# A change to a kernel

A Trainium2 kernel in Tile. Each change is traced through the code before it is run; then its result is given, and at the end why.

## The inputs

From the reference program:

~~~python
D_MODEL = 1024
BATCH = 1
SEQ = 256
DEPTH = 2
GRID_W = 64
CTX_LEN = 256
N_MIXERS = 2
NORM_EPS = 1e-6
RW_HEAD = 64
RW_HEADS = D_MODEL // RW_HEAD
DECAY_LORA = 64
AAA_LORA = 64
GATE_LORA = 128
LNX_EPS = 64e-5
DA_HEADS = 8
DA_HEAD = D_MODEL // (2 * DA_HEADS)
QBLOCK = 128
ROPE_BASE = 10000.0
ROPE_FREQS = DA_HEAD // 4
N_GROUPS = 4
EXPERTS_PER_GROUP = 8
TOP_K_IN_GROUP = 2
D_EXPERT = D_MODEL // 4
kernel_name = 'hybrid_rwkv7_diffattn_hmoe_prefix_dit'
~~~

The reference program's inputs, by name, type and shape:

~~~text
x: float32 [1, 256, 1024]
c: float32 [1, 1024]
ctx: float32 [1, 256, 1024]
c_ctx: float32 [1024]
norm1_g: float32 [2, 1024]
norm2_g: float32 [2, 1024]
w_mod: float32 [2, 1024, 6144]
b_mod: float32 [2, 6144]
rw_mu: float32 [1, 6, 1024]
rw_w_rkv: float32 [1, 3, 1024, 1024]
rw_w0: float32 [1, 2, 1024]
rw_w1: float32 [1, 2, 1024, 64]
rw_w2: float32 [1, 2, 64, 1024]
rw_a0: float32 [1, 2, 1024]
rw_a1: float32 [1, 2, 1024, 64]
rw_a2: float32 [1, 2, 64, 1024]
rw_g1: float32 [1, 1024, 128]
rw_g2: float32 [1, 128, 1024]
rw_k_k: float32 [1, 1024]
rw_k_a: float32 [1, 1024]
rw_r_k: float32 [1, 16, 64]
rw_lnx_g: float32 [1, 1024]
rw_lnx_b: float32 [1, 1024]
rw_w_o: float32 [1, 1024, 1024]
da_w_qkv: float32 [1, 1024, 3072]
da_q_norm_g: float32 [1, 64]
da_k_norm_g: float32 [1, 64]
da_lam_q1: float32 [1, 64]
da_lam_k1: float32 [1, 64]
da_lam_q2: float32 [1, 64]
da_lam_k2: float32 [1, 64]
da_subln_g: float32 [1, 128]
da_w_o: float32 [1, 1024, 1024]
moe_router_g: float32 [2, 1024, 4]
moe_router_g_b: float32 [2, 4]
moe_router_e: float32 [2, 4, 1024, 8]
moe_router_e_b: float32 [2, 4, 8]
moe_w_gate: float32 [2, 4, 8, 1024, 256]
moe_w_up: float32 [2, 4, 8, 1024, 256]
moe_w_down: float32 [2, 4, 8, 256, 1024]
~~~

## The kernel

This version passes the check below. Parts that the changes do not touch are left out, as marked.

~~~python
import math
from contextlib import ExitStack
import numpy as np
import concourse.bass as bass
import concourse.tile as tile
from concourse import mybir
F32 = mybir.dt.float32
F32R = mybir.dt.float32r
BF16 = mybir.dt.bfloat16
I32 = mybir.dt.int32
AF = mybir.ActivationFunctionType
OP = mybir.AluOpType
AX = mybir.AxisListType
PSUM = bass.MemoryType.PSUM
P = 128
# ... lines 16 to 19 left out
CH = 64
NCH = T // CH
# ... lines 22 to 25 left out
def _vec_layout():
    names = ["n1_0", "n2_0", "n1_1", "n2_1"] + [f"mu{j}" for j in range(6)]
    names += ["w0_0", "w0_1", "a0_0", "a0_1", "k_k", "k_a", "r_k", "lnx_g", "lnx_b"]
    for i, n in enumerate(names):
# ... lines 30 to 33 left out
def _cols(v):
    return np.asarray(v).reshape(KT, P).T
def _kpack(w):
    k, n = w.shape
    return w.reshape(k // P, P, n).transpose(1, 0, 2)
def pack(inp):
    g = {k: np.asarray(v) for k, v in inp.items()}
    a = {}
    xa = np.concatenate([g["ctx"][0], g["x"][0]], axis=0)
    a["xT"] = _kpack(xa.T)
    a["cT"] = np.stack([_cols(g["c_ctx"]), _cols(g["c"][0])], axis=2)
    vec = {
        "n1_0": g["norm1_g"][0], "n2_0": g["norm2_g"][0], "n1_1": g["norm1_g"][1], "n2_1": g["norm2_g"][1],
        "w0_0": g["rw_w0"][0, 0], "w0_1": g["rw_w0"][0, 1], "a0_0": g["rw_a0"][0, 0], "a0_1": g["rw_a0"][0, 1],
        "k_k": g["rw_k_k"][0], "k_a": g["rw_k_a"][0], "r_k": g["rw_r_k"][0].reshape(-1),
# ... lines 49 to 52 left out
    a["vecs"] = np.concatenate([_cols(vec[n]) for n in _VEC_NAMES], axis=1)
    a["bmod"] = np.stack([g["b_mod"][i].reshape(48, P).T for i in range(2)], axis=1)
    a["wmod"] = g["w_mod"].reshape(2, KT, P, 3, 2048).transpose(0, 3, 1, 2, 4)
    w1 = g["rw_w1"][0].transpose(1, 0, 2).reshape(D, P)
    a1 = g["rw_a1"][0].transpose(1, 0, 2).reshape(D, P)
    a["lora1"] = np.stack([_kpack(w1), _kpack(a1), _kpack(g["rw_g1"][0])], axis=1)
    a["lora2"] = np.stack([g["rw_w2"][0].reshape(P, D), g["rw_a2"][0].reshape(P, D), g["rw_g2"][0]], axis=1)
    a["wrkv"] = g["rw_w_rkv"][0].reshape(3, KT, P, 4, 256).transpose(0, 3, 2, 1, 4)
    a["wo0"] = g["rw_w_o"][0].reshape(KT, P, 4, 256).transpose(2, 1, 0, 3)
    a["wqkv"] = g["da_w_qkv"][0].reshape(KT, P, 12, 256).transpose(2, 1, 0, 3)
    a["wo1"] = g["da_w_o"][0].reshape(KT, P, 4, 256).transpose(2, 1, 0, 3)
    a["dav"] = np.stack([np.tile(g["da_q_norm_g"][0], 2), np.tile(g["da_k_norm_g"][0], 2), g["da_subln_g"][0]], axis=1)
    a["dal"] = np.stack([g["da_lam_q1"][0], g["da_lam_q2"][0], g["da_lam_k1"][0], g["da_lam_k2"][0]], axis=1)
    a["rope"] = _rope()
    for i in range(2):
        rt = np.concatenate([g["moe_router_g"][i], g["moe_router_e"][i].transpose(1, 0, 2).reshape(D, 32)], axis=1)
        rb = np.concatenate([g["moe_router_g_b"][i], g["moe_router_e_b"][i].reshape(32)])
        a[f"wrt{i}"] = _kpack(rt)
        a[f"brt{i}"] = np.broadcast_to(rb, (P, 36))
    gate = g["moe_w_gate"].reshape(2, 32, KT, P, 256)
    up = g["moe_w_up"].reshape(2, 32, KT, P, 256)
    gu = np.concatenate([gate, up], axis=4).transpose(0, 1, 3, 2, 4).reshape(2, 32, P, KT * 512)
    dn = g["moe_w_down"].reshape(2, 32, 2, P, D).transpose(0, 1, 3, 2, 4).reshape(2, 32, P, 2 * D)
    a["wexp"] = np.concatenate([gu, dn], axis=3)
    a["consts"], a["consts2"] = _consts()
    return {k: np.ascontiguousarray(v) for k, v in a.items()}
def _rope():
    row = np.repeat(np.arange(NC_ // 64), 64)
    col = np.tile(np.arange(64), NC_ // 64)
    inv = np.float32(10000.0) ** (-np.arange(16, dtype=np.float32) / np.float32(16))
    ang = np.stack([row, col], -1).astype(np.float32)[:, :, None] * inv
    cos, sin = np.cos(ang), np.sin(ang)
    C = np.ones((P, T), np.float32)
    S = np.zeros((P, T), np.float32)
    sw = np.zeros((P, P), np.float32)
    for r in range(P):
# ... lines 89 to 91 left out
        S[r, NC_:] = sin[:, ax, f] * (-1 if hf == 0 else 1)
        sw[r ^ 16, r] = 1
    return np.concatenate([C, S, sw], axis=1)
CST = {}
SCAN_CST = ("mup", "id2", "mgk0", "mgk1", "qm", "eye", "smask")
def _consts():
    i = np.arange(P)
    c = {}
    c["ident"] = np.eye(P)
    c["ones"] = np.ones((P, P))
    c["blk"] = (i[:, None] // 64 == i[None, :] // 64).astype(np.float64)
    sel = np.zeros((P, 8))
# ... lines 104 to 107 left out
    r64 = i % 64
    col = np.arange(64)
    up = (col[None, :] > r64[:, None])
    upi = (col[None, :] >= r64[:, None])
    lo = (col[None, :] < r64[:, None])
    loi = (col[None, :] <= r64[:, None])
    c["mup"] = up
    c["id2"] = (col[None, :] == r64[:, None])
    c["mgk0"] = np.concatenate([up, upi], 1)
    c["mgk1"] = np.concatenate([lo, loi], 1)
# ... lines 118 to 127 stand in the diff
    c["r4"] = np.broadcast_to(4.0 - np.arange(4), (P, 4))
    c["r8"] = np.broadcast_to(8.0 - np.arange(8), (P, 8))
    c["iota"] = np.broadcast_to(np.arange(128.0), (P, 128))
    c["thr"] = np.broadcast_to(np.arange(1, 8) * 64.0, (P, 7))
    c["er"] = np.broadcast_to(np.arange(32.0), (P, 32))
    c["pidx"] = i[:, None]
    c["e64"] = np.broadcast_to(np.arange(32.0) * 64, (P, 32))
    c["tri"] = (i[:, None] < i[None, :])
    parts = []
    for which in range(2):
        off = 0
        out = []
        for n, v in c.items():
# ... lines 141 to 145 left out
            out.append(v)
        parts.append(np.concatenate(out, 1))
    return parts
_consts()
class Prog:
# ... lines 151 to 157 left out
    def cst(self, n):
        i, o, w = CST[n]
        return (self.consts, self.consts2)[i][:, o:o + w]
# ... lines 161 to 165 left out
    def gemv_steps(self, layer, b, wpool, pspool, spool, tags=(("gv_ps", 1), ("gv_pm", 1)), wb=2, cut=1,
                   rtag="gv_rows"):
        nc = self.nc
        ps = pspool.tile([P, 512], F32, name="gv_ps", tag=tags[0][0], bufs=tags[0][1])
        n = 4 // cut
        for k in range(KT):
            for u in range(cut):
                w = wpool.tile([P, 512 * n], F32, name="wmod", tag="wmod", bufs=wb)
                nc.sync.dma_start(w, self.A["wmod"][layer, b, k, :, u * 512 * n:(u + 1) * 512 * n])
                for g in range(n):
                    gq = u * n + g
                    nc.tensor.matmul(ps[32 * gq:32 * gq + 32, :], self.cst_c[:, k, :], w[:, g * 512:(g + 1) * 512],
                                     start=(k == 0), stop=(k == 7))
                yield
        rows = spool.tile([P, 512], F32, name="gv_rows", tag=rtag, bufs=1)
        nc.scalar.copy(rows, ps)
        yield
        pm = pspool.tile([P, 4, 4, 2], F32, name="gv_pm", tag=tags[1][0], bufs=tags[1][1])
        for s in range(4):
            nc.tensor.matmul(pm[:, s].rearrange("p g r -> p (g r)"), rows[:, s * P:(s + 1) * P],
                             self.cst("sel"), start=True, stop=True)
# ... lines 187 to 191 left out
    def build(self):
        tc, nc, A = self.tc, self.nc, self.A
        with ExitStack() as es:
# ... lines 195 to 217 left out
            for i, n in enumerate(["w0_0", "w0_1", "a0_0", "a0_1"]):
# ... lines 219 to 244 left out
    def rstd(self, ss_ps, pool, n, width, eps_col, tag):
        nc = self.nc
        sd = pool.tile([P, width], F32, name=tag + "_sd", tag=tag + "_sd", bufs=1)
        nc.scalar.activation(sd, ss_ps, AF.Sqrt, bias=self.epsc[:, eps_col:eps_col + 1], scale=1.0 / n)
# ... lines 249 to 251 left out
    def rwkv(self):
        tc, nc, A = self.tc, self.nc, self.A
        with ExitStack() as es:
# ... lines 255 to 257 left out
            self.id2 = self.cst("id2")
# ... lines 259 to 272 left out
            xp = self.es.enter_context(tc.tile_pool(name="xp", bufs=1, side="right"))
            self.X1 = xp.tile([P, KT, T], F32, name="X1")
            self.H2 = xp.tile([P, KT, T], F32, name="H2")
            segs = ((0, slice(0, NC_)), (1, slice(NC_, T)))
# ... lines 277 to 282 left out
    def rwkv_features(self):
        tc, nc, A = self.tc, self.nc, self.A
        RS, wh, ah, gh, l2 = self.rw
        with ExitStack() as es:
# ... lines 287 to 289 left out
            pp = es.enter_context(tc.tile_pool(name="f_ps", bufs=2, space=PSUM))
# ... lines 291 to 293 left out
            for k in range(KT):
                sq = sp.tile([P, T], F32, name="sq", tag="sq")
                nc.scalar.activation(sq, xT[:, k, :], AF.Square)
                nc.tensor.matmul(ss, self.cst("ones"), sq, start=(k == 0), stop=(k == 7))
            rs = self.rstd(ss, mp, D, T, 0, "n1")
            with tc.tile_pool(name="f_wm", bufs=4) as wm:
# ... lines 300 to 311 left out
            for k in range(KT):
                t = sp.tile([P, T], F32, name="xn", tag="sq")
                nc.vector.tensor_tensor(t, xT[:, k, :], rs, OP.mult)
                for s in range(2):
                    nc.scalar.activation(H[:, k, s, 1:NC_ + 1], t[:, s * NC_:(s + 1) * NC_], AF.Identity,
                                         bias=sh[:, k, s:s + 1], scale=sc1[:, k, s:s + 1])
# ... lines 318 to 328 left out
            nc.scalar.copy(ah, lps[1])
            nc.scalar.activation(gh, lps[2], AF.Tanh, scale=0.5)
# ... lines 331 to 333 left out
            for j in (1, 0, 2):
# ... lines 335 to 340 left out
                for pq in range(4):
                    w = wp.tile([P, KT, 256], F32, name="wr", tag="wr", bufs=3)
                    nc.sync.dma_start(w, A["wrkv"][j, pq])
                    for h in range(2):
                        p = pq * 2 + h
                        ps = pp.tile([P, T], F32, name="prj", tag="prj", bufs=2)
                        for k in range(KT):
                            nc.tensor.matmul(ps, w[:, k, h * P:(h + 1) * P], mx[:, k, :], start=(k == 0),
                                             stop=(k == 7))
                        o = sp.tile([P, T], F32, name="rkv_o", tag="rkv_o", bufs=3)
                        nc.scalar.copy(o, ps)
                        nc.sync.dma_start(RS[p, :, j, :], o)
                        if j == 1:
                            sq = sp.tile([P, T], F32, name="ksq", tag="sq")
                            nc.scalar.activation(sq, ps, AF.Square, scale=self.vec("k_k", p))
                            s2 = pp.tile([P, T], F32, name="kss", tag="lora", bufs=3)
                            nc.tensor.matmul(s2, self.cst("blk"), sq, start=True, stop=True)
# ... lines 358 to 360 left out
                            nc.sync.dma_start(RS[p, :, 3, :], kk)
    def rwkv_scan(self):
        with self.tc.manual_schedule(engines={mybir.EngineType.PE}):
            self.rwkv_scan_body()
    def rwkv_scan_body(self):
        tc, nc, A = self.tc, self.nc, self.A
        RS, wh, ah, gh, l2 = self.rw
        order = [list(range(8)), [3, 2, 1, 0, 7, 6, 5, 4]]
        ident = self.cst("ident")
        HS = (slice(0, 64), slice(64, 128))
# ... lines 371 to 381 stand in the diff
            def pair(o, a, b, start, stop=True):
                for hs in HS:
                    nc.tensor.matmul(o[hs], a[hs], b[hs], start=start, stop=stop, skip_group_check=True)
            def c3(t):
                return t.rearrange("p (c t) -> p c t", t=CH)
            def feats(p, st):
# ... lines 388 to 394 stand in the diff
                for z in range(2):
                    zs = HS[z]
                    pw = ps.tile([P, T], F32, name="pw", tag="mm", bufs=1)
                    nc.tensor.matmul(pw, l2[zs, 0, p * P:(p + 1) * P], wh[zs, :], start=True, stop=True)
                    sw = sb.tile([P, T], F32, name="sw", tag="sw", bufs=1)
                    nc.scalar.activation(sw, pw, AF.Tanh, bias=self.hb[:, z, p:p + 1], scale=0.5)
                    nc.gpsimd.tensor_scalar(sw, sw, 0.5, 0.5, op0=OP.mult, op1=OP.add)
                    yield
                    pa = ps.tile([P, T], F32, name="pa", tag="mm", bufs=1)
                    nc.tensor.matmul(pa, l2[zs, 1, p * P:(p + 1) * P], ah[zs, :], start=True, stop=True)
                    at = sb.tile([P, T], F32, name="at", tag="at", bufs=1)
                    nc.scalar.activation(at, pa, AF.Tanh, bias=self.hb[:, 2 + z, p:p + 1], scale=0.5)
                    gs = sb.tile([P, T], F32, name="gs", tag="gs", bufs=1)
                    nc.vector.tensor_tensor_scan(gs, self.cst("smask"), sw, 0.0, OP.mult, OP.add)
                    yield
                    kd = f2[:, z, :]
                    nc.scalar.activation(kd, at, AF.Identity, bias=self.ka1[:, p:p + 1], scale=self.kah[:, p:p + 1])
                    nc.gpsimd.tensor_tensor(kd, kd, rk[:, 1, :], OP.mult)
                    nc.vector.scalar_tensor_tensor(at, at, 1.0, rk[:, 3, :], op0=OP.add, op1=OP.mult)
                    yield
                    ep, em = EPs[z][:, 0], EPs[z][:, 1]
                    nc.scalar.activation(em[:, :, 1:CH + 1], c3(gs), AF.Exp, scale=-DECAY)
                    nc.scalar.activation(ep[:, :, 1:CH + 1], c3(gs), AF.Exp, scale=DECAY)
                    nc.gpsimd.tensor_copy(E[:, z, :], em[:, :, CH])
                    xc, inc = slice(0, CH), slice(1, CH + 1)
                    er, ea, eb = (em[:, :, inc], em[:, :, xc], ep[:, :, inc]) if z == 0 else \
                        (ep[:, :, xc], ep[:, :, inc], em[:, :, xc])
                    yield
                    nc.vector.tensor_tensor(F[:, z, :, 0:64], c3(rk[:, 3, :]), ea, OP.mult)
                    nc.gpsimd.tensor_tensor(BKT[:, z, :, 64:128], c3(kd), eb, OP.mult)
                    yield
                    nc.vector.scalar_tensor_tensor(BKT[:, z, :, 0:64], c3(at), -0.5, eb, op0=OP.mult, op1=OP.mult)
                    yield
                    nc.vector.tensor_tensor(F[:, z, :, 64:128], c3(rk[:, 0, :]), er, OP.mult)
                    yield
                s = sb.tile([P, T], F32, name="bs", tag="gs", bufs=1)
                nc.gpsimd.tensor_tensor(s, f2[:, 0, :], f2[:, 1, :], OP.add)
                nc.vector.scalar_tensor_tensor(s, s, self.vec("r_k", p), rk[:, 0, :], op0=OP.mult, op1=OP.mult)
                yield
                pb = ps.tile([P, T], F32, name="pb", tag="mm", bufs=1)
                nc.tensor.matmul(pb, self.cst("blk"), s, start=True, stop=True)
                bv = sb.tile([P, T], F32, name="bv", tag="bv", bufs=3)
                nc.vector.tensor_tensor(bv, pb, rk[:, 2, :], OP.mult)
                st["bv"] = bv
                yield
            def gram_n(p, st):
                F, BKT = st["F"], st["BKT"]
                NN = sb.tile([P, 2, NCH, CH], F32, name="NN", tag="NN", bufs=1)
                st["NN"] = NN
                up = self.cst("mup")[:, None, :].to_broadcast([P, NCH, CH])
                for z in range(2):
                    g = ps.tile([P, NCH, CH], F32, name="gn", tag="g", bufs=3)
                    for c in range(NCH):
                        a, b = F[:, z, c, 0:64], BKT[:, z, c, 0:64]
                        if z == 0:
                            a, b = b, a
                        pair(g[:, c, :], a, b, True)
                        if c % 4 == 3:
                            yield
# ... lines 454 to 460 stand in the diff
                    if c == 3:
# ... lines 462 to 504 stand in the diff
                st["LX"] = LX
                n = NN.rearrange("p z c t -> p t (z c)")
# ... lines 507 to 513 stand in the diff
                    if q == 0:
                        nc.vector.tensor_scalar(L, W, qm[:, 0:1], None, op0=OP.mult)
# ... lines 516 to 522 stand in the diff
                    nc.vector.tensor_tensor(tv, L[:, s + 1:32, s:s + 1].to_broadcast([P, m, w]),
                                            X[:, s:s + 1, 0:w].to_broadcast([P, m, w]), OP.mult)
                    nc.vector.tensor_tensor(X[:, s + 1:32, 0:w], X[:, s + 1:32, 0:w], tv, OP.add)
                    yield
                DD = sb.tile([P, 2, T], F32, name="DD", tag="W", bufs=1)
                Dd = DD[:, 0, :].rearrange("p (c d q) -> p c d q", d=2, q=16)
                nc.vector.transpose(Dd.rearrange("p c d q -> p c (d q)"), X.rearrange("p t c -> p c t"))
                Dv = Dd.rearrange("p c d q -> p q (c d)")
                DT = DD[:, 1, :].rearrange("p (t c) -> p t c", c=32)
                nc.vector.transpose(DT, Dv)
                yield
                yield
                tp = ps.tile([P, 16, 32], F32, name="tl", tag="g", bufs=3)
                Q = [(slice(64 * h, 64 * h + 32), slice(64 * h + 32, 64 * h + 64)) for h in range(2)]
                for j in range(16):
                    z, c = j // 8, j % 8
                    for h, (q0, q1) in enumerate(Q):
                        nc.tensor.matmul(tp[q1, j, :], NN[q0, z, c, 32:64], Dv[q0, j, :], start=True, stop=True,
                                         tile_position=(64 * h, 64 * h + 32))
                    if j % 8 == 7:
                        yield
                TL = sb.tile([P, T], F32, name="TL", tag="X", bufs=1).rearrange("p (t c) -> p t c", c=32)
# ... lines 545 to 555 stand in the diff
                    for h, (q0, q1) in enumerate(Q):
                        nc.tensor.matmul(xp[q0, 0, c, :], TL[q1, c, :], DT[q1, c, :], start=True, stop=True,
                                         tile_position=(64 * h + 32, 64 * h))
                        nc.tensor.matmul(xp[q1, 1, c, :], DT[q1, 8 + c, :], TL[q1, 8 + c, :], start=True, stop=True,
# ... lines 560 to 614 stand in the diff
            def finish(p, st):
                py = st["py"]
                y = sb.tile([P, T], F32, name="y", tag="y", bufs=1)
                nc.scalar.copy(y, py)
                if "y" in self.dbg:
                    nc.sync.dma_start(self.dbg["y"][:, p, :], y)
                yield
                pm = ps.tile([P, T], F32, name="pm", tag="mm", bufs=1)
                nc.tensor.matmul(pm, self.cst("blk"), y, start=True, stop=True)
                nc.vector.scalar_tensor_tensor(y, pm, -1.0 / 64, y, op0=OP.mult, op1=OP.add)
                yield
                sq = sb.tile([P, T], F32, name="ysq", tag="ysq", bufs=1)
                nc.scalar.activation(sq, y, AF.Square)
                yield
                pv = ps.tile([P, T], F32, name="pv", tag="mm", bufs=1)
                nc.tensor.matmul(pv, self.cst("blk"), sq, start=True, stop=True)
                nc.scalar.activation(sq, pv, AF.Ln, bias=self.epsc[:, 2:3], scale=1.0 / 64)
                nc.scalar.activation(sq, sq, AF.Exp, scale=-0.5)
                yield
                nc.vector.tensor_tensor(y, y, sq, OP.mult)
                yield
                nc.scalar.activation(y, y, AF.Identity, bias=self.vec("lnx_b", p), scale=self.vec("lnx_g", p))
                nc.gpsimd.tensor_tensor(y, y, st["bv"], OP.add)
                yield
                pg = ps.tile([P, T], F32, name="pg", tag="mm", bufs=1)
# ... lines 640 to 642 left out
                yield
            def gemv(bank):
                yield from self.gemv_steps(*bank, sb, ps, sb, (("gv", 1), ("mm", 1)), cut=2, rtag="ysq")
            def run(main, subs):
                subs = [[g, n, a, b, 0] for g, n, a, b in subs]
                i = 0
                for _ in main:
                    for s in subs:
# ... lines 651 to 656 left out
                for s in subs:
# ... lines 658 to 661 left out
            sts = [{} for _ in range(KT)]
            def before(i):
                yield from gram_n(i, sts[i])
                yield from solve(i, sts[i])
            for _ in feats(0, sts[0]):
                pass
            run(before(0), [(grams(0, sts[0]), 26, 0, 30), (feats(1, sts[1]), 16, 0, 40)])
            for i in range(KT):
                subs = []
                if i > 0:
# ... lines 672 to 680 stand in the diff
            for _ in finish(KT - 1, sts[KT - 1]):
                pass
    def out_proj(self, ztile, wname, layer, seg_cols, X1, H2, gname, TT, load_res):
        tc, nc, A = self.tc, self.nc, self.A
        sc = self.scale_cols(layer, gname, 4, f"sc2_{layer}")
        sh = self.modcols(layer, 3)
        m2 = self.modcols(layer, 2)
        with ExitStack() as es:
            wp = es.enter_context(tc.tile_pool(name="o_w", bufs=3))
            sp = es.enter_context(tc.tile_pool(name="o_s", bufs=2))
            pp = es.enter_context(tc.tile_pool(name="o_ps", bufs=2, space=PSUM))
# ... lines 692 to 694 left out
            for pq in range(4):
                w = wp.tile([P, KT, 256], F32, name="wo", tag="wo")
                nc.sync.dma_start(w, A[wname][pq])
                for h in range(2):
                    p = pq * 2 + h
                    ps = pp.tile([P, TT], F32, name="o_prj", tag="prj", bufs=2)
                    for k in range(KT):
                        nc.tensor.matmul(ps, w[:, k, h * P:(h + 1) * P], ztile[:, k, :], start=(k == 0),
                                         stop=(k == 7))
                    for s, cs in seg_cols:
                        nc.vector.scalar_tensor_tensor(X1[:, p, cs], ps[:, cs], m2[:, p, s:s + 1], X1[:, p, cs],
# ... lines 706 to 708 left out
                    nc.tensor.matmul(ss, self.cst("ones"), sq, start=(p == 0), stop=(p == 7))
            rs = self.rstd(ss, sp, D, TT, 0, "n2")
            for p in range(KT):
                nc.vector.tensor_tensor(H2[:, p, :], X1[:, p, :], rs, OP.mult)
                for s, cs in seg_cols:
                    nc.scalar.activation(H2[:, p, cs], H2[:, p, cs], AF.Identity, bias=sh[:, p, s:s + 1],
                                         scale=sc[:, p, s:s + 1])
    def attention(self):
        tc, nc, A = self.tc, self.nc, self.A
        X1, H2 = self.X1, self.H2
        ident = self.cst("ident")
        li = 0.8 - 0.6 * math.exp(-0.3)
        segs = ((0, slice(0, NC_)), (1, slice(NC_, T)))
        with ExitStack() as es:
            ap = es.enter_context(tc.tile_pool(name="a_p", bufs=1))
            Z1 = ap.tile([P, KT, NC_], F32, name="Z1")
            with ExitStack() as es2:
                pp = es2.enter_context(tc.tile_pool(name="a_ps", bufs=2, space=PSUM))
# ... lines 727 to 730 left out
                C, S, SW = rope[:, 0:T], rope[:, T:2 * T], rope[:, 2 * T:]
# ... lines 732 to 738 left out
                nc.tensor.matmul(lp, self.cst("ones")[0:64, :], pr, start=True, stop=True)
# ... lines 740 to 747 left out
                for k in range(KT):
                    sq = sp.tile([P, T], F32, name="a_sq", tag="sq")
                    nc.scalar.activation(sq, X1[:, k, :], AF.Square)
                    nc.tensor.matmul(ss, self.cst("ones"), sq, start=(k == 0), stop=(k == 7))
# ... lines 752 to 755 left out
                for k in range(KT):
                    nc.vector.tensor_tensor(H1[:, k, :], X1[:, k, :], rs, OP.mult)
                    for s, cs in segs:
                        nc.scalar.activation(H1[:, k, cs], H1[:, k, cs], AF.Identity, bias=sh[:, k, s:s + 1],
                                             scale=sc[:, k, s:s + 1])
# ... lines 761 to 764 left out
                def rnorm(ps_in, n, width, tag):
                    r = sp.tile([P, width], F32, name=tag, tag=tag)
                    nc.scalar.activation(r, ps_in, AF.Ln, bias=self.epsc[:, 0:1], scale=1.0 / n)
                    nc.scalar.activation(r, r, AF.Exp, scale=-0.5)
                    return r
                for which, dstT, n0 in ((1, Kt, 0), (0, Qt, NC_)):
                    w_ = T - n0
                    for pq in range(4):
                        w = wp.tile([P, KT, 256], F32, name="wq", tag="wq")
                        nc.sync.dma_start(w, A["wqkv"][which * 4 + pq])
                        for h in range(2):
                            p = pq * 2 + h
                            ps = pp.tile([P, w_], F32, name="a_prj", tag="prj", bufs=2)
                            for k in range(KT):
                                nc.tensor.matmul(ps, w[:, k, h * P:(h + 1) * P], H1[:, k, n0:T], start=(k == 0),
                                                 stop=(k == 7))
                            sq = sp.tile([P, w_], F32, name="q_sq", tag="sq")
                            nc.scalar.activation(sq, ps, AF.Square)
                            rw = sp.tile([P, w_], F32, name="q_raw", tag="q_raw")
                            nc.scalar.activation(rw, ps, AF.Copy, scale=dav[:, which:which + 1])
                            s2 = pp.tile([P, w_], F32, name="q_ss", tag="aux", bufs=2)
                            nc.tensor.matmul(s2, self.cst("blk"), sq, start=True, stop=True)
# ... lines 787 to 790 left out
                            nc.vector.tensor_tensor(t, sw, S[:, n0:T], OP.mult)
# ... lines 792 to 794 left out
                for pq in range(4):
                    w = wp.tile([P, KT, 256], F32, name="wq", tag="wq")
                    nc.sync.dma_start(w, A["wqkv"][8 + pq])
                    for i in range(4):
                        ps = pp.tile([P, 256], F32, name="v_prj", tag="prj", bufs=2)
                        for k in range(KT):
                            nc.tensor.matmul(ps, H1[:, k, i * P:(i + 1) * P], w[:, k, :], start=(k == 0), stop=(k == 7))
                        nc.scalar.copy(V1[:, i, pq * 256:(pq + 1) * 256], ps)
                for h in range(8):
                    AT = sp.tile([P, 4, 2, P], F32, name="AT", tag="AT")
                    for qt in range(2):
                        pe = []
                        zz = sp.tile([P, 2], F32, name="zz", tag="zz")
                        for m in range(2):
                            ms = slice(64 * m, 64 * m + 64)
# ... lines 810 to 812 left out
                            nc.vector.tensor_reduce(mx, scp, AX.X, OP.max)
                            nc.vector.tensor_scalar(mx, mx, -0.125, None, op0=OP.mult)
                            e = sp.tile([P, T], F32, name="pe", tag="pe", bufs=4)
                            nc.scalar.activation(e, scp, AF.Exp, bias=mx, scale=0.125, accum_out=zz[:, m:m + 1])
                            pe.append(e)
# ... lines 818 to 823 left out
                        for kt in range(4):
                            nc.tensor.transpose(tp[:, kt, :], pe[0][:, kt * P:(kt + 1) * P], ident)
                        nc.scalar.copy(AT[:, :, qt, :], tp)
# ... lines 827 to 833 left out
                    nc.tensor.matmul(s2, self.cst("ones"), sq, start=True, stop=True)
# ... lines 835 to 838 left out
            self.out_proj(Z1, "wo1", 1, ((1, slice(0, NC_)),), self.X1, self.H2, "n2_1", NC_, None)
            self.dump("x3", self.X1)
    def moe(self, layer, TT):
# ... lines 842 to 845 left out
        ident = self.cst("ident")
        with ExitStack() as es:
            mp = es.enter_context(tc.tile_pool(name=f"m{layer}", bufs=1))
            wp = es.enter_context(tc.tile_pool(name=f"m{layer}w", bufs=3))
            pp = es.enter_context(tc.tile_pool(name=f"m{layer}p", bufs=1, space=PSUM))
# ... lines 851 to 866 left out
            nc.vector.tensor_tensor(lg, lp, brt[:, None, :].to_broadcast([P, NT, 36]), OP.add)
# ... lines 868 to 870 left out
            def bc(t, n):
                return t[:, :, None].to_broadcast([P, NT, n])
            def first_max(vals, mx, rc, n, name):
                eq = st(name + "q", NT, n)
                nc.vector.tensor_tensor(eq, vals, bc(mx, n), OP.is_ge)
                nc.vector.tensor_tensor(eq, eq, self.cst(rc)[:, None, :].to_broadcast([P, NT, n]), OP.mult)
                m = st(name + "m", NT)
                nc.vector.tensor_reduce(m, eq, AX.X, OP.max)
# ... lines 879 to 883 left out
            nc.vector.tensor_reduce(gm, gl, AX.X, OP.max)
# ... lines 885 to 889 left out
            nc.vector.tensor_reduce(gz, ge, AX.X, OP.add)
            te = st("te", NT, 4, 8)
            nc.vector.tensor_tensor(te, lg[:, :, 4:36].rearrange("p n (g e) -> p n g e", e=8),
                                    ohg[:, :, :, None].to_broadcast([P, NT, 4, 8]), OP.mult)
            el = st("el", NT, 8)
            nc.vector.tensor_reduce(el, te.rearrange("p n g e -> p n e g"), AX.X, OP.add)
            m1 = st("m1", NT)
            nc.vector.tensor_reduce(m1, el, AX.X, OP.max)
# ... lines 898 to 901 left out
            nc.vector.tensor_reduce(m2, el2, AX.X, OP.max)
# ... lines 903 to 913 left out
            for j, oh in enumerate((oh1, oh2)):
                m = st(f"M{j}", NT, 4, 8)
                nc.vector.tensor_tensor(m, ohg[:, :, :, None].to_broadcast([P, NT, 4, 8]),
                                        oh[:, :, None, :].to_broadcast([P, NT, 4, 8]), OP.mult)
                Ms.append(m.rearrange("p n g e -> p n (g e)"))
# ... lines 919 to 926 left out
            for i in range(NT):
                for j in range(i + 1):
                    nc.tensor.matmul(rp[:, i, :], self.cst("tri" if j == i else "ones"), M[:, j, :], start=(j == 0),
                                     stop=(j == i))
            rank = st("rank", NT, 32)
            nc.scalar.copy(rank, rp)
# ... lines 933 to 937 left out
            for i in range(NT):
                nc.tensor.matmul(cp_, self.cst("ones"), M[:, i, :], start=(i == 0), stop=(i == NT - 1))
# ... lines 940 to 942 left out
            nc.vector.tensor_tensor(B, cnt[:, :, None].to_broadcast([P, 32, NI]),
                                    self.cst("thr")[:, None, 0:NI].to_broadcast([P, 32, NI]), OP.is_gt)
# ... lines 945 to 1004 left out
            xp = es.enter_context(tc.tile_pool(name=f"m{layer}x", bufs=1, side="right"))
# ... lines 1006 to 1150 left out
~~~

## The check

Each version is built for the chip and then run in the instruction-level simulator with its race detector on. The run must end, and the outputs must be finite and agree with the reference within bounds. A version can fail by a data race, a semaphore race, a deadlock, NaN or inf, wrong values, a read of memory that it has not written, or a refusal by the build. The simulator fills memory that was never written with NaN and refuses most reads of bytes that still belong to an earlier tile. Tile gives a tile its slot at its first write; tiles of one tag take their slots in the order in which the code first writes them, while other ready work may be reordered; a deadlock over slots is found when the kernel is built. The race detector takes semaphore waits and drains, with what follows from them, as order. Queue order serves between TensorE's matmuls and transposes, except in the row-tile case below; on another engine it does not order a compute instruction's write after an earlier compute instruction's read, whatever the distance. It also counts as data races, when nothing orders them, two engines on one PSUM bank and 32-partition quadrant, reads included; two matmuls from different row tiles of one tiling mode into one bank and quadrant; and two Pool instructions in which different Q7 cores both read or both write the same 16 partitions, the cores being counted from each operand's start partition. A wait on an engine's compute instruction covers its earlier compute instructions. Most reads of SBUF or PSUM bytes last written under another tensor's name are refused, padding included.

## Change 1, to the kernel above

~~~diff
--- before.py
+++ after.py
@@ -118,10 +118,7 @@
     q = (i // 32) % 2
     c["qm"] = np.stack([q == 0, q == 1], 1)
     dup = (i % 32) // 16
-    eye = np.zeros((P, 32, 16))
-    for t in range(32):
-        eye[dup == t % 2, t, t // 2] = 1
-    c["eye"] = eye.reshape(P, 512)
+    c["eye"] = np.repeat(np.stack([dup == 0, dup == 1], 1), 16, axis=1)
     sm = np.ones((P, T))
     sm[:, ::CH] = 0
     c["smask"] = sm
@@ -371,11 +368,12 @@
         with ExitStack() as es:
             sb = es.enter_context(tc.tile_pool(name="s_sb", bufs=1))
             ps = es.enter_context(tc.tile_pool(name="s_ps", bufs=1, space=PSUM))
-            LXs = [sb.tile([P, 2, NCH, CH], F32, name=f"LX{i}") for i in range(2)]
+            LXs = [sb.tile([P, 2, NCH, 2, CH], F32, name=f"LX{i}") for i in range(2)]
             for lx in LXs:
                 for h in range(2):
-                    nc.gpsimd.memset(lx[64 * h + 32:64 * h + 64, 0, :, 0:32], 0.0)
-                    nc.gpsimd.memset(lx[64 * h:64 * h + 32, 1, :, 32:64], 0.0)
+                    nc.gpsimd.memset(lx[HS[1 - h], :, :, h, :], 0.0)
+                    nc.gpsimd.memset(lx[64 * h + 32:64 * h + 64, 0, :, h, 0:32], 0.0)
+                    nc.gpsimd.memset(lx[64 * h:64 * h + 32, 1, :, h, 32:64], 0.0)
             EPs = [sb.tile([P, 2, NCH, CH + 1], F32, name=f"EP{z}") for z in range(2)]
             for ep in EPs:
                 nc.gpsimd.memset(ep[:, :, :, 0:1], 1.0)
@@ -388,7 +386,7 @@
                 rk = sb.tile([P, 4, T], F32, name="rkvk", tag="rkvk", bufs=2)
                 nc.sync.dma_start(rk, RS[p])
                 F = sb.tile([P, 2, NCH, P], F32, name="F", tag="F", bufs=3)
-                BKT = sb.tile([P, 2, NCH, P], F32, name="BKT", tag="BKT", bufs=2)
+                BKT = sb.tile([P, 2, NCH, P], F32, name="BKT", tag="BKT", bufs=1)
                 E = sb.tile([P, 2, NCH], F32, name="E", tag="E", bufs=3)
                 f2 = sb.tile([P, 2, T], F32, name="f2", tag="f2", bufs=1)
                 st.update(V=rk[:, 2, :], F=F, BKT=BKT, E=E)
@@ -454,7 +452,8 @@
                     nc.vector.tensor_tensor(NN[:, z], g, up, OP.mult)
             def grams(p, st):
                 F, BKT, V = st["F"], st["BKT"], st["V"]
-                VT = sb.tile([P, NCH, CH], F32, name="VT", tag="VT", bufs=2)
+                VT = sb.tile([P, NCH, CH], F32, name="VT", tag="VT", bufs=1)
+                UV = sb.tile([P, 2, NCH, 2, CH], F32, name="UV", tag="UV", bufs=2)
                 vt = ps.tile([P, NCH, CH], F32, name="vt", tag="g", bufs=3)
                 for c in range(NCH):
                     pair(vt[:, c, :], V[:, c * CH:(c + 1) * CH], self.id2, True)
@@ -462,43 +461,48 @@
                         yield
                 nc.scalar.copy(VT, vt)
                 yield
-                GK = sb.tile([P, 2, NCH, P], F32, name="GK", tag="GK", bufs=2)
-                AB = sb.tile([P, 2, NCH, CH], F32, name="AB", tag="AB", bufs=2)
+                vt2 = ps.tile([P, NCH, CH], F32, name="vt2", tag="g", bufs=3)
+                for c in range(NCH):
+                    nc.tensor.matmul(vt2[64:128, c, :], V[0:64, c * CH:(c + 1) * CH], self.id2[0:64], start=True, stop=True)
+                for z in range(2):
+                    nc.scalar.copy(UV[64:128, z, :, 1, :], vt[64:128])
+                yield
+                for z in range(2):
+                    nc.scalar.copy(UV[64:128, z, :, 0, :], vt2[64:128])
+                AR = sb.tile([P, 2, NCH, 2, CH], F32, name="AR", tag="AR", bufs=2)
                 BK = sb.tile([P, 2, NCH, P], F32, name="BK", tag="BK", bufs=2)
                 AV = sb.tile([P, 2, NCH, CH], F32, name="AV", tag="AV", bufs=2)
+                st.update(UV=UV, AR=AR, BK=BK, AV=AV)
                 for z in range(2):
-                    mk = self.cst(f"mgk{z}")[:, None, :].to_broadcast([P, 4, P])
-                    for cg in range(2):
-                        c4 = slice(cg * 4, cg * 4 + 4)
-                        g = ps.tile([P, 4, P], F32, name="gk", tag="g", bufs=3)
-                        for ci in range(4):
-                            pair(g[:, ci, :], BKT[:, z, cg * 4 + ci, 64:128], F[:, z, cg * 4 + ci, :], True)
-                            if ci % 2:
-                                yield
-                        nc.vector.tensor_tensor(GK[:, z, c4, :], g, mk, OP.mult)
+                    AK = sb.tile([P, NCH, CH], F32, name="AK", tag="AK", bufs=1)
+                    mk, mr = (self.cst(f"mgk{z}")[:, None, o:o + CH].to_broadcast([P, NCH, CH]) for o in (0, CH))
+                    g = ps.tile([P, NCH, CH], F32, name="ak", tag="g", bufs=3)
+                    for c in range(NCH):
+                        pair(g[:, c, :], BKT[:, z, c, 64:128], F[:, z, c, 0:64], True)
+                        if c % 4 == 3:
+                            yield
+                    nc.vector.tensor_tensor(AK, g, mk, OP.mult)
                     for cg in range(2):
                         c4 = slice(cg * 4, cg * 4 + 4)
                         g = ps.tile([P, 4, P], F32, name="tp", tag="g", bufs=3)
                         for ci in range(4):
-                            for q in range(2):
-                                pair(g[:, ci, HS[q]], BKT[:, z, cg * 4 + ci, HS[q]], self.id2, True)
+                            nc.tensor.matmul(g[:, ci, :], BKT[:, z, cg * 4 + ci, :], ident, start=True, stop=True)
                             if ci % 2:
                                 yield
                         nc.scalar.copy(BK[:, z, c4, :], g)
+                        g = ps.tile([P, NCH, CH], F32, name="ar", tag="g", bufs=3)
+                        for c in range(NCH):
+                            nc.tensor.matmul(g[:, c, :], BKT[HS[cg], z, c, :], F[HS[cg], z, c, 64:128], start=True,
+                                             stop=True)
+                            if c % 4 == 3:
+                                yield
+                        nc.vector.tensor_tensor(AR[:, z, :, cg, :], g, mr, OP.mult)
                     g = ps.tile([P, NCH, CH], F32, name="av", tag="g", bufs=3)
                     for c in range(NCH):
-                        pair(g[:, c, :], GK[:, z, c, 0:64], VT[:, c, :], True)
+                        pair(g[:, c, :], AK[:, c, :], VT[:, c, :], True)
                         if c % 4 == 3:
                             yield
                     nc.scalar.copy(AV[:, z], g)
-                    g = ps.tile([P, NCH, CH], F32, name="ab", tag="g", bufs=3)
-                    for c in range(NCH):
-                        pair(g[:, c, :], BKT[:, z, c, 0:64], F[:, z, c, 64:128], True)
-                        if c % 4 == 3:
-                            yield
-                    nc.vector.tensor_tensor(AB[:, z], g, self.cst(f"mgk{z}")[:, None, 64:128].to_broadcast(
-                        [P, NCH, CH]), OP.mult)
-                st.update(VT=VT, GK=GK, AB=AB, BK=BK, AV=AV)
             def solve(p, st):
                 NN = st["NN"]
                 LX = LXs[p % 2]
@@ -507,7 +511,10 @@
                 L = sb.tile([P, 2, T], F32, name="L", tag="L", bufs=1).rearrange("p a (b c) -> p (a b) c", c=32)
                 qm = self.cst("qm")
                 X = sb.tile([P, T], F32, name="X", tag="X", bufs=1).rearrange("p (t c) -> p t c", c=16)
-                nc.gpsimd.tensor_copy(X.rearrange("p t c -> p (t c)"), self.cst("eye"))
+                Xf = X.rearrange("p t c -> p (t c)")
+                nc.gpsimd.memset(Xf, 0.0)
+                for d in range(2):
+                    nc.gpsimd.tensor_copy(Xf[:, 16 * d::33], self.cst("eye")[:, 16 * d:16 * d + 16])
                 for q in range(2):
                     W = sb.tile([P, 2, T], F32, name="W", tag="W", bufs=1).rearrange("p a (b c) -> p (a b) c", c=32)
                     nc.vector.transpose(W, n[:, 32 * q:32 * q + 32, None, :].to_broadcast([P, 32, 2, 16]))
@@ -516,7 +523,7 @@
                     else:
                         nc.vector.scalar_tensor_tensor(L, W, qm[:, 1:2], L, op0=OP.mult, op1=OP.add)
                     yield
-                tmp = sb.tile([P, 256], F32, name="xt", tag="xt", bufs=1)
+                tmp = sb.tile([P, 144], F32, name="xt", tag="xt", bufs=1)
                 for s in range(31):
                     m, w = 31 - s, s // 2 + 1
                     tv = tmp[:, 0:m * w].rearrange("p (m w) -> p m w", w=w)
@@ -545,11 +552,11 @@
                 for q0, q1 in Q:
                     nc.scalar.copy(TL[q1], tp[q1])
                 yield
-                for q0, q1 in Q:
-                    nc.vector.tensor_copy(LX[q0, 0, :, 0:32], DT[q0, 0:8, :])
-                    nc.vector.tensor_copy(LX[q1, 0, :, 32:64], DT[q1, 0:8, :])
-                    nc.vector.tensor_copy(LX[q0, 1, :, 0:32], Dv[q0, 8:16, :])
-                    nc.vector.tensor_copy(LX[q1, 1, :, 32:64], Dv[q1, 8:16, :])
+                for h, (q0, q1) in enumerate(Q):
+                    nc.vector.tensor_copy(LX[q0, 0, :, h, 0:32], DT[q0, 0:8, :])
+                    nc.vector.tensor_copy(LX[q1, 0, :, h, 32:64], DT[q1, 0:8, :])
+                    nc.vector.tensor_copy(LX[q0, 1, :, h, 0:32], Dv[q0, 8:16, :])
+                    nc.vector.tensor_copy(LX[q1, 1, :, h, 32:64], Dv[q1, 8:16, :])
                 yield
                 xp = ps.tile([P, 2, NCH, 32], F32, name="xp", tag="g", bufs=3)
                 for c in range(NCH):
@@ -560,55 +567,58 @@
                                          tile_position=(64 * h + 32, 64 * h + 32))
                     if c == 3:
                         yield
-                for q0, q1 in Q:
-                    nc.scalar.copy(LX[q0, 0, :, 32:64], xp[q0, 0])
-                    nc.scalar.copy(LX[q1, 1, :, 0:32], xp[q1, 1])
+                for h, (q0, q1) in enumerate(Q):
+                    nc.scalar.copy(LX[q0, 0, :, h, 32:64], xp[q0, 0])
+                    nc.scalar.copy(LX[q1, 1, :, h, 0:32], xp[q1, 1])
                 yield
             def chain(p, st):
-                F, VT, GK, AB, BK, AV, LX, E = (st[n] for n in ("F", "VT", "GK", "AB", "BK", "AV", "LX", "E"))
-                SU = sb.tile([P, 2, NCH, 2, CH], F32, name="SU", tag="SU", bufs=1)
+                F, UV, AR, BK, AV, LX, E = (st[n] for n in ("F", "UV", "AR", "BK", "AV", "LX", "E"))
+                S = sb.tile([P, 2, NCH, CH], F32, name="S", tag="S", bufs=1)
                 py = ps.tile([P, T], F32, name="py", tag="py", bufs=1)
                 st["py"] = py
                 nc.vector.memset(py, 0.0)
                 def ys(i, z):
                     c = order[z][i]
                     o = py[:, c * CH:(c + 1) * CH]
-                    pair(o, VT[:, c, :], GK[:, z, c, 64:128], False, False)
                     if i > 0:
-                        pair(o, SU[:, z, c, 0, :], F[:, z, c, 64:128], False, False)
-                    pair(o, SU[:, z, c, 1, :], AB[:, z, c, :], False, False)
+                        pair(o, S[:, z, c, :], F[:, z, c, 64:128], False, False)
+                    for h in range(2):
+                        nc.tensor.matmul(o[HS[h]], UV[:, z, c, h, :], AR[:, z, c, h, :], start=False, stop=False,
+                                         skip_group_check=True)
                 pcs, bss = [None, None], [None, None]
                 for i in range(8):
                     for z in range(2):
                         c = order[z][i]
-                        pc = ps.tile([P, 3, CH], F32, name=f"pc{z}", tag=f"pc{z}", bufs=1)
+                        pc = ps.tile([P, 4, CH], F32, name=f"pc{z}", tag=f"pc{z}", bufs=1)
                         pcs[z] = pc
                         if i > 0:
-                            pair(pc[:, 0, :], F[:, z, c, 0:64], SU[:, z, c, 0, :], True)
+                            pair(pc[:, 0, :], F[:, z, c, 0:64], S[:, z, c, :], True, False)
                             bs = sb.tile([P, CH], F32, name="bs", tag=f"Bs{z}", bufs=2)
                             nc.vector.tensor_tensor(bs, pc[:, 0, :], AV[:, z, c, :], OP.add)
+                            if i < 7:
+                                pair(pc[:, 3, :], self.id2, S[:, z, c, :], False, False)
                         else:
                             bs = AV[:, z, c, :]
                         bss[z] = bs
-                        if i < 7:
-                            pair(pc[:, 2, :], BK[:, z, c, 64:128], VT[:, c, :], i == 0, False)
-                            if i > 0:
-                                pair(pc[:, 2, :], self.id2, SU[:, z, c, 0, :], False, False)
                         yield
                     for z in range(2):
                         c = order[z][i]
-                        pair(pcs[z][:, 1, :], LX[:, z, c, :], bss[z], False)
-                        nc.scalar.copy(SU[:, z, c, 1, :], pcs[z][:, 1, :])
+                        for h in range(2):
+                            nc.tensor.matmul(pcs[z][0:64, 1 + h, :], LX[:, z, c, h, :], bss[z], start=(i == 0), stop=False,
+                                             skip_group_check=True)
+                        nc.scalar.copy(UV[0:64, z, c], pcs[z][0:64, 1:3, :])
                         if i > 0:
                             ys(i - 1, z)
                         yield
                     for z in range(2):
                         c = order[z][i]
                         if i < 7:
-                            pair(pcs[z][:, 2, :], BK[:, z, c, 0:64], SU[:, z, c, 1, :], False)
+                            for h in range(2):
+                                nc.tensor.matmul(pcs[z][HS[h], 3, :], BK[:, z, c, HS[h]], UV[:, z, c, h, :], start=(i == 0),
+                                                 stop=True, skip_group_check=True)
                             cn = order[z][i + 1]
                             ce = c if z == 0 else cn
-                            nc.scalar.activation(SU[:, z, cn, 0, :], pcs[z][:, 2, :], AF.Copy, scale=E[:, z, ce:ce + 1])
+                            nc.scalar.activation(S[:, z, cn, :], pcs[z][:, 3, :], AF.Copy, scale=E[:, z, ce:ce + 1])
                         yield
                 for z in range(2):
                     ys(7, z)
@@ -672,9 +682,9 @@
                     subs.append((finish(i - 1, sts[i - 1]), 7, 0, 14))
                 if i + 1 < KT:
                     subs.append((before(i + 1), 49, 0, 47))
-                    subs.append((grams(i + 1, sts[i + 1]), 26, 2, 36))
+                    subs.append((grams(i + 1, sts[i + 1]), 28, 2, 28))
                 if i + 2 < KT:
-                    subs.append((feats(i + 2, sts[i + 2]), 16, 8, 46))
+                    subs.append((feats(i + 2, sts[i + 2]), 16, 20, 46))
                 if i < len(banks):
                     subs.append((gemv(banks[i]), 17, 4, 44))
                 run(chain(i, sts[i]), subs)
~~~

### Trace

1. The hunks in order.
- `eye` shrinks from 512 to 32 columns.
- `LXs` gain a head axis, [P,2,8,2,64], with a new Pool memset on `lx[HS[1 - h], :, :, h, :]`.
- `BKT` goes from bufs 2 to 1.
- `grams`: `VT` bufs 1; new `UV`, `AR` (bufs 2), `AK`, and PSUM `vt2` and `ar` on tag `g`; `GK` and `AB` go; the `tp` matmuls use K=128.
- `X` is built by a Pool memset and two strided copies; `tmp` goes from 256 to 144 columns.
- `LX` copies are indexed by h.
- `chain`: `SU` becomes `S`, `pc` has 4 slots, U goes into `UV[0:64]`, `start=` flags change.
- `run` tuples: grams (28,2,28), feats (16,20,46). The prologue call is unchanged.

2. SBUF per partition. Added: LX +8192 B, UV +16384, AR +16384, AK +2048. Removed: BKT 8192, VT 2048, GK 16384, AB 8192, SU to S 4096, eye 1920, tmp 448. That is +43008 − 41280 = +1728 B. The other pools are left out, so the total cannot be formed. In PSUM, `pc` is 1024 B, still one bank.

3. `X` and `tmp`. The old entry t, t//2 lies at 16t + t//2. Even t=2u gives 33u, odd t gives 33u+16. `Xf[:, 0::33]` has 16 elements ending at 495, `Xf[:, 16::33]` has 16 ending at 511. Both match `eye[:, 16d:16d+16]`. Each Q7 core keeps its own 16 partitions, all operands starting at partition 0. For `tmp`, m·w is 31 at s=0, 17·8=136 at s=14, 15·9=135 at s=16, 16 at s=30. The peak 136 fits in 144.

4. LX memsets. For h=0: partitions 64–127 at head 0, then 32–63 at z=0 columns 0:32, then 0–31 at z=1 columns 32:64. For h=1, `lx[0:64,:,:,1,:]` shares partitions with h=0's memsets but with different bytes. Do different Q7 cores write the same 16 partitions? Counted from the start partition, the memset on 0:64 writes partitions 32–47 with core 2, while `lx[32:64, 0, :, 0, 0:32]` writes them with core 0. Likewise 96–111 are written by core 2 (64:128) and by core 0 (96:128). The bytes are disjoint, so no data dependency forces a wait. The old code had a similar pair, `lx[32:64]` followed by `ep[:, :, :, 0:1]` over 128 partitions, but that was on another tensor. This stays a possible race, met only if the kernel builds. Coverage is complete: the copies fill the remaining diagonal quadrants.

5. `BKT` with one slot: where does BKT(p+1) get its first write relative to the last readers of BKT(p)? In `feats` the first write is `nc.gpsimd.tensor_tensor(BKT[:, z, :, 64:128], ...)`, after four yields, so in step 5 of 16. That write needs the release of BKT(p), which depends on all its readers. The readers in `grams` are the `ak`, `tp` and `ar` matmuls. Counting yields gives 1+1+1 at the head and 12 per z (ak 2, two times tp 2 plus ar 2, av 2), 27 in all. The last reader is `ar` for z=1, cg=1, in steps 24 and 25. These matmuls run under `manual_schedule(engines={PE})`.

6. Steady state, i=0. grams(1) is spread over main steps 2 to 28, so step 25 of 28 falls near 2+26·25/28 ≈ 25. feats(2) runs over 20 to 46, so step 5 of 16 falls near 20+26·5/16 ≈ 28. `before(1)` reads BKT only in its first four steps. So the readers of BKT(1) are traced before the first write of BKT(2), which is what the retimed tuples achieve. The pacing lines of `run` (651–656) are left out; an even spread over [a,b) is read from the tuples.

7. Prologue: `run(before(0), [(grams(0, sts[0]), 26, 0, 30), (feats(1, sts[1]), 16, 0, 40)])`. feats(1) step 5 falls near main step 12, and grams(0) step 25 near step 29. BKT(1)'s first write is therefore traced about 17 steps before the last reader of BKT(0). With bufs=2 it took the other slot; now it must wait. Whether that closes a cycle depends on what PE holds in between.

8. The cycle through `mm`, `at` and `sw`. `BKT[:, z, :, 0:64]` of feats(1), z=0 (step 6, main ≈15) reads `at`, and it cannot run until BKT(0) is released. For z=1, step 8 (main ≈20) issues `pw` (tag `mm`, bufs=1); its reader needs `sw`, whose earlier tile is freed by the scan, so it proceeds. Step 9 (main ≈22) issues `pa`, which also proceeds once `pw` is read. Its reader `activation(at, pa, ...)` needs the single `at` slot, held until the blocked BKT write. So `pa` holds `mm`. The next `mm` user is `pb` at step 16, main ≈40, after the last `ar` matmul near 29. PE is not blocked by `mm` before the `ar` matmuls, provided ScalarE and VectorE work may pass the stuck instructions, which Tile allows for ready work. The `g` evacuations (`BK`, `AR`, `AV`, `AK`) do not depend on feats(1). In `solve`, the tags L, W and X are its own. So the suspected cycle opens: the `ar` matmuls run, BKT(0) is released and feats(1) resumes. This margin rests on the left-out pacing.

9. Tag `g`, 3 slots. `vt` is read by `VT` and the two `UV[...,1,:]` copies before the yield, and `vt2` right after it. `vt2` is written only on 64:128 and read only there. No `g` tile is held long. `UV(p+1)` takes the second slot while chain(p) uses the first.

10. Row tiles in `pc`. `pair(pc[:, 3, :], id2, S)` writes from rows 0–63 into partitions 0–63 and from rows 64–127 into 64–127, in different quadrants. `ar` uses one row tile per PSUM tile. The new K=128 matmuls into `pc` and `py` are of another tiling mode. In `ys`, `pair` keeps row tile h on partitions HS[h]. `vt2` uses rows 0–63 only.

11. Written-bits in `pc`. At i=0 both LX matmuls have `start=True` on partitions 0–63. Each overwrites its own slot, and the second clears only bits. The BK matmuls then start and overwrite slot 3. At i>0 `pair(pc[:, 0, :], ..., True, False)` clears the bank's bits on all four quadrants. The `id2` pair overwrites slot 3, the LX matmuls overwrite slots 1 and 2, and BK accumulates onto slot 3. The Trainium skill, PSUM — Partial Sum Buffer, states exactly this overwrite-where-clear rule.

12. Values. `BKT[:,z,c,:]` times `ident` gives rows (B tokens, K tokens) by 128 channels. `UV[:,z,c,h,:]` stacks U_h on 0–63 and V_h on 64–127, from `vt2` (head 0) and `vt[64:128]` (head 1). BK·UV is Bᵀ·U + Kᵀ·V. `AR` stacks the masked B·R and K·R blocks. The LX zeros remove the other head from `bss`. `UV[0:64, z, c]` is written in phase two, before the BK matmul and `ys` read it. `S` is first read at i=1, after its write at i=0.

13. Weighing. Values, bits and coverage close. Two faults remain possible: a slot deadlock on `BKT` in the prologue, which step 8 opens, and the Pool memsets of step 4, whose core mapping differs on shared partitions without shared bytes. Space grows by under 2 KiB. The riskiest new access is BKT(1)'s first write, released by the `ar` matmuls traced ahead of `pb`. A pass is forecast, narrowly, with a race or deadlock next.

Verdict before the run: it passes the check (chance of passing: 52 in 100).

### Result

The version passed the check.

## Why change 1 passed

A near version failed with a data race:

~~~text
PsumBankConflict: PSUM bank conflict (core 0): PE WRITE(ar_1002) and the earlier PE WRITE(ar_1002) both use PSUM bank 1, partitions 0-31, and nothing orders them: the earlier instruction is PE instruction #352 and engine PE is only synchronized with PE instructions through #331. PSUM collision: two Tensor Engine matmuls from different row tiles (stationary operands at SBUF partitions 0 and 64, tiling mode 64x128) write the same PSUM bank quadrant (partitions 0-127 and 0-127) without ordering. The PE array runs different row tiles of one tiling mode concurrently; on trn2 this is NRT error 1004 (PSUM_COLLISION) at 4 or more fp32 columns per matmul and silently wrong sums at 1-2 columns.
[cut]
~~~

From that version to this one (the hunks that bear on the fault; 4 others are left out):

~~~diff
--- before.py
+++ after.py
@@ -369,9 +369,10 @@
             sb = es.enter_context(tc.tile_pool(name="s_sb", bufs=1))
             ps = es.enter_context(tc.tile_pool(name="s_ps", bufs=1, space=PSUM))
-            LXs = [sb.tile([P, 2, NCH, CH], F32, name=f"LX{i}") for i in range(2)]
+            LXs = [sb.tile([P, 2, NCH, 2, CH], F32, name=f"LX{i}") for i in range(2)]
             for lx in LXs:
                 for h in range(2):
-                    nc.gpsimd.memset(lx[64 * h + 32:64 * h + 64, 0, :, 0:32], 0.0)
-                    nc.gpsimd.memset(lx[64 * h:64 * h + 32, 1, :, 32:64], 0.0)
+                    nc.gpsimd.memset(lx[HS[1 - h], :, :, h, :], 0.0)
+                    nc.gpsimd.memset(lx[64 * h + 32:64 * h + 64, 0, :, h, 0:32], 0.0)
+                    nc.gpsimd.memset(lx[64 * h:64 * h + 32, 1, :, h, 32:64], 0.0)
             EPs = [sb.tile([P, 2, NCH, CH + 1], F32, name=f"EP{z}") for z in range(2)]
             for ep in EPs:
@@ -490,14 +491,11 @@
                                 yield
                         nc.scalar.copy(BK[:, z, c4, :], g)
-                        g = ps.tile([P, 4, 2, CH], F32, name="ar", tag="g", bufs=3)
-                        for ci in range(4):
-                            c = cg * 4 + ci
-                            for h in range(2):
-                                nc.tensor.matmul(g[:, ci, h, :], BKT[HS[h], z, c, :], F[HS[h], z, c, 64:128], start=True,
-                                                 stop=True)
-                            if ci % 2:
+                        g = ps.tile([P, NCH, CH], F32, name="ar", tag="g", bufs=3)
+                        for c in range(NCH):
+                            nc.tensor.matmul(g[:, c, :], BKT[HS[cg], z, c, :], F[HS[cg], z, c, 64:128], start=True,
+                                             stop=True)
+                            if c % 4 == 3:
                                 yield
-                        nc.vector.tensor_tensor(AR[:, z, c4].rearrange("p c h t -> p (c h) t"),
-                                                g.rearrange("p c h t -> p (c h) t"), mr, OP.mult)
+                        nc.vector.tensor_tensor(AR[:, z, :, cg, :], g, mr, OP.mult)
                     g = ps.tile([P, NCH, CH], F32, name="av", tag="g", bufs=3)
                     for c in range(NCH):
@@ -607,6 +605,6 @@
                         c = order[z][i]
                         for h in range(2):
-                            nc.tensor.matmul(pcs[z][0:64, 1 + h, :], LX[HS[h], z, c, :], bss[z][HS[h]], start=(i == 0),
-                                             stop=False, skip_group_check=True)
+                            nc.tensor.matmul(pcs[z][0:64, 1 + h, :], LX[:, z, c, h, :], bss[z], start=(i == 0), stop=False,
+                                             skip_group_check=True)
                         nc.scalar.copy(UV[0:64, z, c], pcs[z][0:64, 1:3, :])
                         if i > 0:
~~~

The exposed place is the new K=64 matmuls, because `HS[0]` and `HS[1]` select two different row tiles. In `ar` the stationary `BKT[HS[cg], z, c, :]` has 128 columns, so each matmul writes partitions 0-127, all four quadrants of the bank. The rule is in the message and agrees with the Trainium skill, PSUM — Partial Sum Buffer: different row tiles of one tiling mode must not write one bank and quadrant unordered, and queue order does not order them.

The near version looped `for h in range(2)` into one tile, `g[:, ci, h, :]`. Its message names `ar_1002`, bank 1, stationary operands at partitions 0 and 64, mode 64x128. The passing code allocates `g = ps.tile([P, NCH, CH], F32, name="ar", ...)` inside the `cg` loop and uses only `HS[cg]` in it: 8·64·4 = 2048 B, one bank for one row tile. The original `pair` was safe because row tile h wrote only `o[hs]`, its own quadrants.

The near version also wrote `pcs[z][0:64, 1 + h, :]` from `LX[HS[h], z, c, :]`, two row tiles onto partitions 0-63 of one bank. That is likely the same fault; not run. The passing `LX[:, z, c, h, :]` spans 128 partitions, and the memset on `lx[HS[1 - h], :, :, h, :]` cancels the other head.

On a chip. No chip run of this version is shown, and a pass in the simulator leaves that open.

The trace in hindsight. Step 10 decided it: "`ar` uses one row tile per PSUM tile", with the K=128 matmuls into `pc`. One phrase of step 4 is inexact: the copies fill more than "the remaining diagonal quadrants", since `LX[q0, 0, :, h, 32:64]` and `LX[q1, 1, :, h, 0:32]` are off-diagonal blocks filled from `xp`; coverage is still complete. Steps 6 to 8 rested on the left-out pacing lines of `run`, and step 2 could not form a total. The pass settles three doubts: the single `BKT` slot gives no deadlock at build, SBUF fits, and the detector reported no race on the `LX` memsets of step 4. What orders those memsets is not printed; by the check's rule an unordered pair of that kind counts as a race. The near version lacked the overlapping `lx[HS[1 - h], ...]` memset."}

To carry over. When a change adds matmuls whose operands are 64-partition slices, list for each PSUM tile the start partitions of the stationary operands and the output partitions. Unordered, two row tiles of one mode may share a bank only on different quadrants.
